# A change to a kernel

A Trainium2 kernel in raw Bass. Each change is traced through the code before it is run; then its result is given, and at the end why.

## The inputs

From the reference program:

~~~python
D_MODEL = 1024
BATCH = 1
SEQ = 256
DEPTH = 2
DEC_BATCH = 1
DEC_SEQ = 256
PAST_LEN = 128
N_MIXERS = 2
N_A_LAYERS = (DEPTH + 1) // 2
N_B_LAYERS = DEPTH // 2
N_HEADS = 4
HEAD_DIM = D_MODEL // N_HEADS
CHUNK = 128
N_GATE_COLS = 4 * N_HEADS
M_INIT = -1e30
HEAD_NORM_EPS = 1e-6
CONV_W = 3
N_EXPERTS = 16
N_GROUPS = 4
EXPERTS_PER_GROUP = N_EXPERTS // N_GROUPS
TOP_K = 2
D_EXPERT = 256
LN_EPS = 1e-5
ALPHA = (2.0 * DEPTH) ** 0.25
BETA = (8.0 * DEPTH) ** -0.25
kernel_name = "hybrid_mlstm_shortconv_grouped_moe_encoder"
F32 = jnp.float32
_drawn_inputs = setup_inputs
def setup_inputs(seed: int = 0) -> dict:
    key = jax.random.key(seed)
    ks = jax.random.split(key, 20)
    d = D_MODEL
    i_bias = _normal(ks[5], (N_A_LAYERS, 2, N_HEADS), 0.1)
    f_bias = jnp.linspace(3.0, 6.0, N_HEADS, dtype=F32)[None, None, :] + _normal(ks[6], (N_A_LAYERS, 2, N_HEADS), 0.1)
    b_gate = jnp.stack([i_bias, f_bias], axis=2).reshape(N_A_LAYERS, N_GATE_COLS)
    return {
        "x_prompt": _normal(ks[0], (BATCH, SEQ, d), 1.0),
        "x_sample": _normal(ks[1], (DEC_BATCH, DEC_SEQ, d), 1.0),
        "router_w": _normal(ks[2], (d, N_EXPERTS), d ** -0.5),
        "router_b": _normal(ks[3], (N_EXPERTS,), 0.01),
        "mlstm_w_in": _normal(ks[4], (N_A_LAYERS, d, 4 * d + N_GATE_COLS), d ** -0.5),
        "mlstm_b_gate": b_gate,
        "mlstm_norm_g": 1.0 + _normal(ks[7], (N_A_LAYERS, d), 0.02),
        "mlstm_w_out": _normal(ks[8], (N_A_LAYERS, d, d), BETA * d ** -0.5),
        "conv_w_in": _normal(ks[9], (N_B_LAYERS, d, 3 * d), d ** -0.5),
        "conv_w": _normal(ks[10], (N_B_LAYERS, CONV_W, d), CONV_W ** -0.5),
        "conv_w_out": _normal(ks[11], (N_B_LAYERS, d, d), BETA * d ** -0.5),
        "ln1_g": 1.0 + _normal(ks[12], (DEPTH, d), 0.02),
        "ln1_b": _normal(ks[13], (DEPTH, d), 0.02),
        "moe_w_gu": _normal(ks[14], (DEPTH, N_EXPERTS, d, 2 * D_EXPERT), d ** -0.5),
        "moe_w_down": _normal(ks[15], (DEPTH, N_EXPERTS, D_EXPERT, d), BETA * D_EXPERT ** -0.5),
        "ln2_g": 1.0 + _normal(ks[16], (DEPTH, d), 0.02),
        "ln2_b": _normal(ks[17], (DEPTH, d), 0.02),
    }
def setup_inputs(seed=0):
    import zlib
    import numpy as np
    out = dict(_drawn_inputs(seed))
    spreads = {}
    factors = {}
    for name, (base, spread) in spreads.items():
        noise = np.random.default_rng([zlib.crc32(name.encode()), seed]).standard_normal(out[name].shape)
        drawn = base * np.exp(spread * noise) if base else spread * noise
        out[name] = __import__('jax').numpy.asarray(drawn.astype(out[name].dtype))
    for name, factor in factors.items():
        out[name] = (out[name] * factor).astype(out[name].dtype)
    return out
~~~

## The kernel

This version passes the check below. Parts that the changes do not touch are left out, as marked.

~~~python
from contextlib import ExitStack
import concourse.bass as bass
from concourse import mybir
ALU = mybir.AluOpType
ACT = mybir.ActivationFunctionType
AX = mybir.AxisListType
F32 = mybir.dt.float32
F32R = mybir.dt.float32r
I32 = mybir.dt.int32
U32 = mybir.dt.uint32
P = 128
NO_ROW = 2048.0
NEG = -1e30
class Steps:
    def __init__(self, engine, sem):
        self.engine, self.sem, self.n, self.turn = engine, sem, 0, 0
# ... lines 17 to 19 left out
    def wait(self, but=0):
        self.engine.wait_ge(self.sem, self.turn + self.n - but)
    def loop(self, turn, per_turn):
        self.turn, self.before, self.per_turn = turn * per_turn, self.n, per_turn
    def end(self, turns):
        assert self.n - self.before == self.per_turn, (self.n - self.before, self.per_turn)
        self.turn, self.n = 0, self.before + turns * self.per_turn
def trunk(nc, x_prompt, x_sample, router_w, router_b, mlstm_w_in, mlstm_b_gate, mlstm_norm_g, mlstm_w_out,
          conv_w_in, conv_w, conv_w_out, ln1_g, ln1_b, moe_w_gu, moe_w_down, ln2_g, ln2_b,
          y_prompt, y_sample, PLACES=P):
    S = x_prompt.shape[1]
    D = x_prompt.shape[2]
    T = 2 * S
    NT = T // P
    KC = D // P
    E = moe_w_gu.shape[1]
    NG, GE = 4, E // 4
    FE = moe_w_down.shape[2]
    NH = mlstm_b_gate.shape[1] // 4
    HD = D // NH
# ... lines 40 to 44 left out
    CG = 512
    assert (S, D, NT, KC, NH, HD, FE) == (256, 1024, 4, 8, 4, 256, 256)
# ... lines 47 to 53 left out
    before = []
# ... lines 55 to 60 left out
    with ctx:
        def sb(name, shape, dt=F32):
            return ctx.enter_context(nc.sbuf_tensor(name, shape, dt))
        def sem(name):
            return ctx.enter_context(nc.semaphore(name))
        arena = sb("arena", [P, 28704])
        xt_hi = sb("xt_hi", [P, KC, T], F32R)
        xt_lo = sb("xt_lo", [P, KC, T], F32R)
        w_hi = sb("w_hi", [P, 2, UNIT], F32R)
        w_lo = sb("w_lo", [P, 2, UNIT], F32R)
        ln_g = sb("ln_g", [P, D])
        ln_b = sb("ln_b", [P, D])
        temp = sb("temp", [P, 3072])
        ident = sb("ident", [P, P])
        pick_head = sb("pick_head", [NH, NH, P])
        mask_fw, mask_bw = ln_b[:, 0:S], ln_b[:, S:2 * S]
# ... lines 77 to 89 stand in the diff
        eps_head = sb("eps_head", [P, 1])
        warm = sb("warm", [P, 2, 2])
        taps = sb("taps", [P, 3, KC])
        cols = sb("cols", [P, 2, 2, NT, NH])
# ... lines 94 to 107 left out
        top = sb("top", [P, 2, NT, E])
# ... lines 109 to 113 left out
        facts = sb("facts", [P, 2, NT, 2], F32R)
        shares = sb("shares", [P, 2, NT, 2], F32R)
# ... lines 116 to 121 left out
        ps = ctx.enter_context(nc.psum_tensor("ps", [P, 8, 512], F32))
        x_dram = [nc.dram_tensor(f"x_of_experts_{n}", (T, D), F32, kind="Internal").ap() for n in range(2)]
        y_dram = [nc.dram_tensor(f"expert_out_{n}", (2 * T, D), F32, kind="Internal").ap() for n in range(2)]
        def raw(slot):
            return arena[:, slot * UNIT:(slot + 1) * UNIT]
        def words(at, n):
            return arena[:, at:at + n]
# ... lines 129 to 146 left out
        of_flat = lambda a: a[:, :, :].rearrange("p c t -> p (c t)")
        xe_hi = of_flat(xt_hi)[:, 0:2048].rearrange("p (b c s) -> p b c s", b=2, c=KC)
        xe_lo = of_flat(xt_lo)[:, 0:2048].rearrange("p (b c s) -> p b c s", b=2, c=KC)
# ... lines 150 to 155 stand in the diff
        h_T = temp[:, 2048:2560].rearrange("p (b k s) -> p b k s", b=2, k=2)
        gate_w = temp[:, 2560:2688].rearrange("p (k n) -> p k n", k=KC)
        r_log, r_prob, r_key = (temp[:, 2560 + 64 * n:2624 + 64 * n] for n in range(3))
# ... lines 159 to 168 left out
        y_back = [raw(slot)[:, 0:D] for slot in (6, 7, 8, 11)]
# ... lines 170 to 180 left out
        s_raw = [sem(f"raw_loaded{s}") for s in range(RINGM)]
# ... lines 182 to 242 left out
        s_gm = sem("slot_gates_multiplied")
# ... lines 244 to 247 left out
        s_ghi = sem("gathered_hi_ready")
        s_glo = sem("gathered_lo_ready")
        s_silu = sem("silu_ready")
# ... lines 251 to 256 stand in the diff
        s_cev = sem("c_read")
        s_hev = sem("h_or_b_read")
        s_conv = sem("convolved_ready")
# ... lines 260 to 266 left out
        late = [{k: sem(f"late{n}_{k}") for k in (
            "w", "free", "oh", "gm", "tab", "ix", "gat", "tr", "xt", "gu", "silu", "h", "htr", "ht", "dn", "ye", "sca")}
            for n in range(2)]
        def raw_count(phase, u, turn=0):
            ring = phases[phase][0]
            return (turn + (before[phase][u % ring] + u // ring + 1)) * 16
# ... lines 273 to 284 left out
        def _(sp):
            x_tiles = [x_prompt[0, 0:P, :], x_prompt[0, P:S, :], x_sample[0, 0:P, :], x_sample[0, P:S, :]]
            def rows4(w, k0, c0):
                return w[k0 * P:(k0 + 4) * P, c0:c0 + CG].rearrange("(k p) n -> p k n", p=P)
            def load(slot, src, k):
                sp.dma_start(raw(slot).rearrange("p (k n) -> p k n", k=k), src).then_inc(s_raw[slot], 16)
            w_in, w_out, cw_in, cw_out = mlstm_w_in[0], mlstm_w_out[0], conv_w_in[0], conv_w_out[0]
            for t in range(NT):
                sp.dma_start(x_in[:, t, :], x_tiles[t]).then_inc(s_x[t], 16)
                if t == 0:
                    sp.dma_start(gate_w[:, :, :], w_in[:, 4 * D:4 * D + 16].rearrange("(k p) n -> p k n", p=P)
                                 ).then_inc(s_par, 16)
                    sp.dma_start(gate_b[:, :], mlstm_b_gate.rearrange("o n -> n o")).then_inc(s_par, 16)
            u = 0
            for half in range(2):
                for part in range(4):
                    for kh in range(2):
                        if u >= RING1:
                            sp.wait_ge(s_lo, u - RING1 + 1)
                        load(u % RING1, rows4(w_in, 4 * kh, part * D + half * CG), 4)
                        u += 1
            for half in range(2):
                for kh in range(2):
                    sp.wait_ge(s_lo, u - RING1 + 1)
                    load(u % RING1, rows4(w_out, 4 * kh, half * CG), 4)
# ... lines 310 to 312 left out
            def stores(call, targets, source, sem):
                for t in range(NT):
                    wait_x(sp, call, t)
                    sp.dma_start(targets[t], source[:, t, :]).then_inc(sem, 16)
            def expert_loads(layer, turn, first):
# ... lines 318 to 321 left out
                for j, k in (in_turn if first else later):
                    e = turn * 4 + j
                    u = 3 * j + k
                    if first and u in (9, 10):
                        if u == 9:
                            stores(2 * layer, tiles(x_dram[layer]), zn, s_st_x)
                            sp.wait_ge(s_st_x, 64 * (layer + 1))
                            sp.wait_ge(s_gat[0], 16 * (E // 2) * layer + 16)
                    elif first and layer == 0:
                        if u < RING1:
                            sp.wait_ge(s_lo, MIX1_UNITS - RING1 + 1 + u)
                        else:
                            sp.wait_ge(s_tr, 16)
                    elif first:
                        if u < RING2:
                            last = max(v for v in range(MIX2_UNITS) if v % RING2 == u)
                            sp.wait_ge(s_lo, SPLIT_CONV + last + 1)
                        else:
                            sp.wait_ge(s_glx, KC)
# ... lines 341 to 347 stand in the diff
                    else:
                        load(u, dn.rearrange("(k p) n -> p k n", p=P), 2)
            def late_loads(layer):
                L = late[layer]
                sp.wait_ge(s_routed, 1 + layer)
                n = sp.value_load(most[0:1, 0:1], min_val=0, max_val=T)
                with sp.If(n > PLACES):
                    sp.wait_ge(s_lo, SPLIT0[layer] + 2 * E)
                    sp.wait_ge(s_dn, 16 * layer + E)
                    for r in range(1, ROUNDS):
                        with sp.Fori(0, E) as e:
                            sp.wait_ge(L["free"], e + ((r - 1) * E + 1))
                            gu = moe_w_gu[layer, bass.ds(e, 1)].rearrange("o r n -> (o r) n")
                            dn = moe_w_down[layer, bass.ds(e, 1)].rearrange("o r n -> (o r) n")
                            for k in range(2):
                                sp.dma_start(raw(k).rearrange("p (k n) -> p k n", k=4), rows4(gu, 4 * k, 0)
                                             ).then_inc(L["w"], 16)
                            sp.dma_start(raw(2).rearrange("p (k n) -> p k n", k=2),
                                         dn.rearrange("(k p) n -> p k n", p=P)).then_inc(L["w"], 16)
                    sp.wait_ge(L["free"], E * (ROUNDS - 1) + 1)
                    sp.wait_ge(L["sca"], 16 * E * (ROUNDS - 1))
            def come_back(layer):
                sp.wait_ge(s_st_x, 64 * (layer + 1))
                sp.wait_ge(s_lo, SPLIT0[layer] + 2 * E)
                sp.dma_start(x_back, x_dram[layer].rearrange("(t p) d -> p t d", p=P)).then_inc(s_xb, 16)
                for b in range(2):
                    sp.wait_ge(s_sca[b], 16 * (E // 2) * (layer + 1))
                for t in range(NT):
                    row = T + t * P
                    sp.dma_start(y_back[t], y_dram[layer][row:row + P, :]).then_inc(s_yb[t][1], 16)
            expert_loads(0, 0, True)
            for turn in range(1, 4):
                expert_loads(0, turn, False)
            late_loads(0)
            order = [(cw_in, part * D + half * CG) for half in range(2) for part in (1, 2, 0)]
            order += [(cw_out, half * CG) for half in range(2)]
            def conv_load(u):
                w, c0 = order[u // 2]
                load(u % RING2, rows4(w, 4 * (u % 2), c0), 4)
            for u in range(RING2):
# ... lines 388 to 394 stand in the diff
                sp.wait_ge(s_lo, SPLIT_CONV + u - RING2 + 1)
                conv_load(u)
            expert_loads(1, 0, True)
            for turn in range(1, 4):
                expert_loads(1, turn, False)
# ... lines 400 to 402 left out
            sp.wait_ge(s_out, 64)
        @block.tensor
        def _(pe):
            def products(out, pairs, first, last):
                for n, (a, b) in enumerate(pairs):
                    ins = pe.matmul(out, a, b, start=first and n == 0, stop=last and n == 2)
# ... lines 409 to 425 left out
            def unit_features(s, kh, bank0, before_bank, count):
                for c in range(4):
                    before_bank(c)
                    for k in range(4):
                        w = slice(k * CG + c * P, k * CG + (c + 1) * P)
                        x = 4 * kh + k
                        ins = products(ps[:, bank0 + c, :],
                                       [(w_hi[:, s, w], xt_hi[:, x, :]), (w_hi[:, s, w], xt_lo[:, x, :]),
                                        (w_lo[:, s, w], xt_hi[:, x, :])],
# ... lines 435 to 439 left out
            def unit_tokens(s, kh, bank0, before_bank, count):
                for t in range(NT):
                    before_bank(t)
                    tok = slice(t * P, (t + 1) * P)
# ... lines 444 to 470 left out
            small_times(gate_w_hi, gate_w_lo, slice(0, T)).then_inc(s_gmm, 1)
# ... lines 472 to 497 left out
            for q, rows in enumerate((rows_a, rows_i)):
                for r in range(2):
                    for t in range(NT):
                        at = ((q * 2 + r) * NT + t) * NH
# ... lines 502 to 548 left out
            def out_projection(layer, first_unit, first_bank, chunks_ready=0):
                def part(half, kh, t):
                    tok = slice(t * P, (t + 1) * P)
                    for k in range(4):
                        w = slice(k * CG, (k + 1) * CG)
                        x = 4 * kh + k
                        ins = products(ps[:, 4 * half + t, :],
                                       [(xt_hi[:, x, tok], w_hi[:, kh, w]), (xt_hi[:, x, tok], w_lo[:, kh, w]),
                                        (xt_lo[:, x, tok], w_hi[:, kh, w])],
                                       kh == 0 and k == 0, kh == 1 and k == 3)
                    if t == 3:
                        ins.then_inc(s_hl, 1)
                    elif kh == 1:
                        ins.then_inc(s_bank, 1)
# ... lines 563 to 608 left out
            def router(layer):
# ... lines 610 to 624 left out
                ins.then_inc(s_gm, 1)
                spin(4, 5)
            def slot_table(facts_of, part, n):
                return pe.matmul(ps[:, 7, part * 2 * E:(part + 1) * 2 * E], one_hot[:, n, :],
                                 facts_of[:, n, :, :].rearrange("p e c -> p (e c)"), start=n == 0,
                                 stop=n == 2 * NT - 1)
            def slots(first):
                return chosen_pad[:, first:first + NT + 1, :].rearrange("p s e -> p (s e)")
            def experts(layer):
                c0 = E * layer
                def tokens_T(e, j):
                    pe.wait_ge(s_gat[j % 2], 16 * ((E // 2) * layer) + gathers(e, j))
                    if e >= 1:
                        pe.wait_ge(s_glo, e + c0)
# ... lines 639 to 642 left out
                def gate_up(e, j):
                    pe.wait_ge(s_glo, e + (c0 + 1))
                    if e >= 2:
                        pe.wait_ge(s_h, e + (c0 - 1))
                    for kh in range(2):
                        pe.wait_ge(s_lo, e * 2 + (SPLIT0[layer] + kh + 1))
                        b = j % 2
                        for k in range(4):
                            w = slice(k * CG, (k + 1) * CG)
# ... lines 652 to 657 left out
                def first_gate_up():
                    pe.wait_ge(s_ghi, c0 + 1)
                    for kh in range(2):
                        pe.wait_ge(s_lo, SPLIT0[layer] + kh + 1)
                        for k in range(4):
                            w, x = slice(k * CG, (k + 1) * CG), 4 * kh + k
                            pe.matmul(ps[:, 2, :], xe_hi[:, 0, x, :], w_hi[:, kh, w], start=x == 0, stop=False)
                            pe.matmul(ps[:, 2, :], xe_hi[:, 0, x, :], w_lo[:, kh, w], start=False, stop=False)
                        if kh == 0:
                            pe.wait_ge(s_glo, c0 + 1)
                        for k in range(4):
                            w, x = slice(k * CG, (k + 1) * CG), 4 * kh + k
                            ins = pe.matmul(ps[:, 2, :], xe_lo[:, 0, x, :], w_hi[:, kh, w], start=False,
                                            stop=x == KC - 1)
                        ins.then_inc(s_hl, 1)
# ... lines 673 to 693 stand in the diff
                def step(e, j, turn, left):
                    hidden_T(e, j)
                    if left > 2:
                        tokens_T(e + 2, (j + 2) % 4)
                    if left > 1:
                        gate_up(e + 1, (j + 1) % 4)
                    down(e, j, turn)
# ... lines 701 to 706 left out
            def late_experts(layer):
                L = late[layer]
                pe.wait_ge(s_routed, layer + 1)
                n = pe.value_load(most[0:1, 0:1], min_val=0, max_val=T)
                with pe.If(n > PLACES):
# ... lines 712 to 718 stand in the diff
                            ins = slot_table(gates, 1, m)
                        ins.then_inc(L["gm"], 1)
                        with pe.Fori(0, E) as e:
# ... lines 722 to 729 left out
                            for k in range(KC):
                                ins = pe.matmul(ps[:, 2, :], late_xT[:, k, :],
                                                raw(k // 4)[:, (k % 4) * CG:(k % 4 + 1) * CG],
# ... lines 733 to 740 left out
                            for half in range(2):
                                for k in range(2):
                                    ins = pe.matmul(ps[:, 5 + half, :], h_T[:, 0, k, :],
                                                    raw(2)[:, k * D + half * CG:k * D + (half + 1) * CG],
# ... lines 745 to 761 left out
            def request_features(kh, b, chunks):
                tok = slice(b * S, (b + 1) * S)
                for c in chunks:
                    for k in range(4):
                        w = slice(k * CG + c * P, k * CG + (c + 1) * P)
# ... lines 767 to 811 left out
        def _(act):
            def unit_hi(n, slot, loaded, parity):
                act.wait_ge(s_raw[slot], loaded)
                act.wait_ge(s_hl, n + 1)
                act.activation(w_hi[:, parity, :], raw(slot), ACT.Copy).then_inc(s_hi, 1)
            def halves_hi(stage, tiles=range(NT)):
                for t in tiles:
                    for half in range(2):
                        act.wait_ge(s_tr, 8 * stage + 2 * t + half + 1)
                        bank = 4 * half + t if stage < 3 else 4 + 2 * (t % 2) + half
                        act.activation(xt_hi[:, 4 * half:4 * half + 4, t * P:(t + 1) * P],
                                       ps[:, bank, :].rearrange("p (c s) -> p c s", c=4),
                                       ACT.Copy).then_inc(s_xth, 1)
# ... lines 825 to 849 left out
            act.activation(gate_w_hi[:, :, :], gate_w[:, :, :], ACT.Copy).then_inc(s_act, 1)
# ... lines 851 to 856 left out
            with act.Fori(0, 2) as half:
                for g in range(4):
# ... lines 859 to 861 left out
                    for c in range(4):
                        wait_bank(act, half * 4 + g, half * 8 + (2 * g + 1), c)
                        bank = ps[:, 4 * (g % 2) + c, :]
                        if g == 0:
                            dst = qT[:, bass.ds(half * 4 + c, 1), :].rearrange("p o t -> p (o t)")
                            act.activation(dst, bank, ACT.Copy).then_inc(s_free, 1)
                        elif g == 1:
                            dst = kT[:, bass.ds(half * 4 + c, 1), :].rearrange("p o t -> p (o t)")
                            act.activation(dst, bank, ACT.Copy, scale=HD ** -0.5).then_inc(s_free, 1)
                        elif g == 2:
                            act.activation(v_ext[:, c, bass.ds(half * 2, 2), 0:HD],
                                           bank.rearrange("p (h d) -> p h d", h=2), ACT.Copy).then_inc(s_free, 1)
                        else:
                            act.activation(o_sig[:, c, bass.ds(half * CG, CG)], bank, ACT.Sigmoid
                                           ).then_inc(s_free, 1)
                unit_hi(half * 8 + 9, 9 % RING1, raw_count(0, 9, half * 2), 1)
# ... lines 878 to 882 left out
            def forward_scale(hb):
                b, h = divmod(hb, NH)
                act.wait_ge(s_rec, hb + 1)
                for it in range(2):
                    act.activation(qT[:, 2 * h + it, b * S:(b + 1) * S], ps[:, 4 + it, 0:HD], ACT.Copy,
# ... lines 888 to 900 left out
            for n in (18, 19):
                unit_hi(n, n % RING1, raw_count(0, n), n % 2)
            mixer_norm(0)
            def experts(layer):
                c0 = E * layer
                def gathered_hi(e, j):
                    act.wait_ge(s_gtr, e + (c0 + 1))
                    act.activation(xe_hi[:, j % 2, :, :],
                                   ps[:, 0:2, :].rearrange("p b (c s) -> p (b c) s", c=4), ACT.Copy
                                   ).then_inc(s_ghi, 1)
                def silu(e, j):
                    act.wait_ge(s_hl, e * 2 + (SPLIT0[layer] + 2 + HL_CREDIT))
# ... lines 913 to 920 stand in the diff
                        act.wait_ge(s_gs, layer + 1)
                    if e >= 2:
                        act.wait_ge(s_sca[j % 2], (e - (j % 2)) * 8 + 16 * (E // 2) * layer)
                    act.activation(ye[:, j % 2, :], ps[:, 5:7, :].rearrange("p b n -> p (b n)"), ACT.Copy,
                                   scale=gate_slot[:, e:e + 1]).then_inc(s_ye, 1)
                def units(e, j, turn, kh):
                    unit_hi(e * 2 + (SPLIT0[layer] + kh), 3 * j + kh, raw_count(1 + 2 * layer, 3 * j + kh, turn), kh)
                def step(e, j, turn, left):
                    hidden_read(e, j)
                    if left > 2:
                        gathered_hi(e + 2, (j + 2) % 4)
                        units(e + 2, (j + 2) % 4, turn + (1 if j >= 2 else 0), 0)
                    if left > 1:
# ... lines 934 to 939 stand in the diff
                units(1, 1, 0, 0)
# ... lines 941 to 946 stand in the diff
                L = late[layer]
                act.wait_ge(s_routed, layer + 1)
                n = act.value_load(most[0:1, 0:1], min_val=0, max_val=T)
                with act.If(n > PLACES):
                    act.wait_ge(s_sca[0], 16 * (E // 2) * (layer + 1))
                    for r in range(1, ROUNDS):
                        with act.Fori(0, E) as e:
                            n = e + ((r - 1) * E + 1)
                            act.wait_ge(L["tr"], n)
                            act.activation(late_xT.rearrange("p c s -> p (c s)"),
                                           ps[:, 0:2, :].rearrange("p b n -> p (b n)"), ACT.Copy).then_inc(L["xt"], 1)
# ... lines 958 to 960 left out
                            act.activation(h_T[:, 0].rearrange("p k s -> p (k s)"), ps[:, 4, 0:2 * P], ACT.Copy
                                           ).then_inc(L["ht"], 1)
                            act.wait_ge(L["dn"], n)
                            act.activation(ye[:, 0, :], ps[:, 5:7, :].rearrange("p b n -> p (b n)"), ACT.Copy,
                                           scale=gate_cur[:, 0:1]).then_inc(L["ye"], 1)
                            act.wait_ge(L["sca"], n * 16)
            def scale_residual(call):
                act.wait_ge(s_xb, 16 * (call // 2 + 1))
                for t in range(NT):
                    act.activation(x_back[:, t, :], x_back[:, t, :], ACT.Copy, scale=ALPHA).then_inc(s_ax, 1)
            experts(0)
            late_experts(0)
            unit_hi(SPLIT_CONV, 0, raw_count(2, 0), 0)
            unit_hi(SPLIT_CONV + 1, 1, raw_count(2, 1), 1)
# ... lines 975 to 982 left out
            with act.Fori(0, 2) as half:
                for g in range(3):
                    for kh in range(2):
                        u = 2 * g + kh + 2
                        if u < 8:
                            unit_hi(half * 6 + (SPLIT_CONV + u), u % RING2, raw_count(2, u, half), kh)
                    if g == 0:
                        for c in range(4):
                            wait_bank(act, half * 3 + 10, half * 6 + (SPLIT_CONV + 1), c)
                            act.activation(c_T[:, c, :], ps[:, c, :], ACT.Copy).then_inc(s_cev, 1)
            for c in range(KC):
                act.wait_ge(s_conv, 4 * (c // 4 + 1))
                act.wait_ge(s_hl, SPLIT_CONV + 12 + HL_CREDIT)
                act.activation(xt_hi[:, c, :], g_T[:, c, :], ACT.Copy).then_inc(s_ghx, 1)
# ... lines 997 to 1005 left out
        def _(dve):
# ... lines 1007 to 1014 left out
            def half_lo(stage, t):
                for half in range(2):
# ... lines 1017 to 1019 left out
                    dve.tensor_tensor(xt_lo[:, 4 * half:4 * half + 4, t * P:(t + 1) * P],
                                      ps[:, bank, :].rearrange("p (c s) -> p c s", c=4),
                                      hb.bitcast(F32), ALU.subtract).then_inc(s_xtl, 1)
# ... lines 1023 to 1089 left out
            dve.tensor_tensor(rout_const[:, :, :], spread[:, 2:4, :],
                              rout_b[:, :].unsqueeze(1).to_broadcast([P, 2, E]), ALU.add).then_inc(s_rc, 1)
# ... lines 1092 to 1094 left out
            def along(rows, r, b):
                part = rows[:, r, b * S:(b + 1) * S]
# ... lines 1097 to 1110 left out
            dve.tensor_scalar(rows_l, rows_m, -1.0, None, ALU.mult).then_inc(s_rowsd, 1)
# ... lines 1112 to 1172 left out
            def request_out(b):
                dve.wait_ge(s_hstd, b + 1)
                do(dve.reciprocal(head_rstd[:, 4 * b:4 * b + 4, :], head_std[:, 4 * b:4 * b + 4, :]))
                for it in range(2):
                    t = 2 * b + it
                    for h in range(NH):
                        part = qT[:, 2 * h + it, b * S:(b + 1) * S]
# ... lines 1180 to 1184 left out
                    dve.tensor_tensor(o, o, qT[:, it:8:2, b * S:(b + 1) * S], ALU.mult).then_inc(s_y, 1)
# ... lines 1186 to 1199 left out
            def mixer_norm(layer, group, unit, slots):
                call = 2 * layer
                def summed(t, half):
# ... lines 1203 to 1205 left out
                    part = z[:, t, half * CG:(half + 1) * CG]
                    dve.scalar_tensor_tensor(out=part, in0=part, scalar=ALPHA, in1=ps[:, 4 * half + t, :],
                                             op0=ALU.mult, op1=ALU.add).then_inc(s_sum, 1)
                    dve.wait_ge(s_sum, 2 * NT * layer + NT * half + t + 1)
                    step_done(dve.bn_stats(stats[:, t, half, :], part))
                def centred(t):
# ... lines 1212 to 1217 left out
                    step_done(dve.scalar_tensor_tensor(out=zn[:, t, :], in0=z[:, t, :], scalar=mean_var[:, t, 0:1],
                                                       in1=ln_g[:, :], op0=ALU.subtract, op1=ALU.mult))
                    dve.wait_ge(s_std, NT * call + t + 1)
                    do(dve.reciprocal(rstd[:, t:t + 1], std[:, t:t + 1]))
                def scaled(t):
                    dve.scalar_tensor_tensor(out=zn[:, t, :], in0=zn[:, t, :], scalar=rstd[:, t:t + 1],
                                             in1=ln_b[:, :], op0=ALU.mult, op1=ALU.add
# ... lines 1225 to 1234 left out
                wide = lambda a, n: a.unsqueeze(2).to_broadcast(list(a.shape) + [n])
                per_token = lambda a: a.rearrange("p (t e) -> p t e", t=NT)
                dve.wait_ge(s_lg, NT * (layer + 1))
                do(dve.tensor_tensor(per_token(r_log), ps[:, 0:NT, 0:E], wide(rstd[:, :], E), ALU.mult))
                do(dve.tensor_tensor(per_token(r_log), per_token(r_log),
                                     rout_const[:, layer, :].unsqueeze(1).to_broadcast([P, NT, E]), ALU.add))
                do(dve.tensor_reduce(r_one[:, :], per_token(r_log), AX.X, ALU.max))
                dve.tensor_tensor(per_token(r_log), per_token(r_log), wide(r_one[:, :], E), ALU.subtract
                                  ).then_inc(s_rlog, 1)
                scaled(NT - 1)
            def expert_sum(call):
                def f(t):
                    for k in range(2):
# ... lines 1248 to 1253 stand in the diff
                in_order = group_first[:, :].unsqueeze(1).to_broadcast([P, NT * NG, GE])
                dve.wait_ge(s_rexp, layer + 1)
                g = groups(r_prob)
# ... lines 1257 to 1268 left out
                step_done(dve.tensor_tensor(groups(r_key), groups(r_key), in_order, ALU.mult))
# ... lines 1270 to 1282 left out
                step_done(dve.scalar_tensor_tensor(out=r_log, in0=r_tops[:, 0, :], scalar=-4.0, in1=r_prob,
                                                   op0=ALU.mult, op1=ALU.add))
                step_done.wait(but=1)
                step_done(dve.tensor_tensor(r_gkey.rearrange("p (t g) -> p t g", t=NT),
                                            r_gkey.rearrange("p (t g) -> p t g", t=NT),
                                            group_first[:, :].unsqueeze(1).to_broadcast([P, NT, NG]), ALU.mult))
# ... lines 1289 to 1293 left out
                step_done(dve.tensor_tensor(groups(r_key), groups(r_key), in_order, ALU.mult))
# ... lines 1295 to 1301 left out
                step_done(dve.tensor_tensor(r_gated[:, 0, :], r_first, r_group, ALU.mult))
                step_done(dve.tensor_tensor(r_gated[:, 1, :], r_second, r_group, ALU.mult))
# ... lines 1304 to 1307 left out
                                            r_gated.rearrange("p k (t g) -> p (k t) g", t=NT), AX.X, ALU.add))
                step_done.wait(but=1)
                for k in range(2):
                    step_done(dve.tensor_tensor(groups(top[:, k].rearrange("p t e -> p (t e)")),
# ... lines 1312 to 1324 stand in the diff
                step_done(dve.scalar_tensor_tensor(out=r_rank, in0=rank, scalar=1.0,
                                                   in1=top[:, :, :, :].rearrange("p k t e -> p k (t e)"),
                                                   op0=ALU.add, op1=ALU.mult))
                step_done.wait()
# ... lines 1329 to 1341 left out
                do(dve.tensor_tensor(gate_of[:, :, :], top_value[:, :, :],
                                     r_one[:, :].unsqueeze(1).to_broadcast([P, 2, NT]), ALU.mult))
                do(dve.tensor_copy(shares[:, :, :, 0], gate_of[:, :, :]))
                do(dve.tensor_tensor(shares[:, :, :, 1], gate_of[:, :, :], shares[:, :, :, 0].bitcast(F32),
                                     ALU.subtract))
                by_expert(gates, shares).then_inc(s_gv, 1)
                dve.wait_ge(s_gm, layer + 1)
                dve.tensor_reduce(gate_slot[:, :], ps[:, 7, 2 * E:4 * E].rearrange("p (e c) -> p e c", c=2), AX.X,
                                  ALU.add).then_inc(s_gs, 1)
            def experts(layer):
                c0 = E * layer
                def gathered_lo(e, j):
                    dve.wait_ge(s_ghi, e + (c0 + 1))
                    dve.tensor_tensor(xe_lo[:, j % 2, :, :], ps[:, 0:2, :].rearrange("p b (c s) -> p (b c) s", c=4),
                                      xe_hi[:, j % 2, :, :].bitcast(F32), ALU.subtract).then_inc(s_glo, 1)
                def hidden(e, j):
                    dve.wait_ge(s_silu, e + (c0 + 1))
                    if e >= 2:
                        dve.wait_ge(s_htr, e + (c0 - 1))
                    dve.tensor_tensor(h_tok[:, j % 2, :], ps[:, 2 + j % 2, FE:2 * FE], silu_g[:, j % 2, :], ALU.mult
# ... lines 1362 to 1368 stand in the diff
                    if left > 1:
# ... lines 1370 to 1375 stand in the diff
                gathered_lo(0, 0)
                units(1, 1, 0)
# ... lines 1378 to 1383 stand in the diff
                L = late[layer]
                dve.wait_ge(s_routed, layer + 1)
                n = dve.value_load(most[0:1, 0:1], min_val=0, max_val=T)
                with dve.If(n > PLACES):
# ... lines 1388 to 1393 stand in the diff
                                                    place[:, m // NT, m % NT:m % NT + 1], ALU.add, ALU.is_equal)
                        ins.then_inc(L["oh"], 1)
                        dve.wait_ge(L["gm"], r)
# ... lines 1397 to 1401 left out
                        with dve.Fori(0, E) as e:
# ... lines 1403 to 1406 left out
                            dve.tensor_tensor(h_tok[:, 0, :], ps[:, 2, FE:2 * FE], silu_g[:, 0, :], ALU.mult
# ... lines 1408 to 1420 left out
            with dve.Fori(0, 2) as half:
                step_done.loop(half, per_half)
                for g in range(3):
# ... lines 1424 to 1426 left out
                    for c in range(4):
                        if g == 1:
                            wait_bank(dve, half * 3 + 11, half * 6 + (SPLIT_CONV + 3), c)
                            dve.wait_ge(s_cev, half * 4 + (c + 1))
                            dve.tensor_tensor(u_T[:, c, :], ps[:, 4 + c, :], c_T[:, c, :], ALU.mult
                                              ).then_inc(s_hev, 1)
                        elif g == 2:
                            wait_bank(dve, half * 3 + 12, half * 6 + (SPLIT_CONV + 5), c)
                            dst = g_T[:, bass.ds(half * 4 + c, 1), :].rearrange("p o t -> p (o t)")
                            dve.tensor_tensor(dst, ps[:, c, :], conv_T[:, c, :], ALU.mult).then_inc(s_hev, 1)
# ... lines 1437 to 1461 left out
        def _(pool):
# ... lines 1463 to 1513 left out
            for t in range(NT):
                pool.tensor_tensor(o_sig[:, t, :], o_sig[:, t, :], ln_g[:, :], ALU.mult).then_inc(s_og, 1)
# ... lines 1516 to 1524 left out
            def experts(layer):
# ... lines 1526 to 1528 left out
                c0 = E * layer
                pool.wait_ge(s_ix, layer + 1)
                def gather(e, j):
                    if e >= 2:
                        pool.wait_ge(s_gtr, e + (c0 - 1))
# ... lines 1534 to 1536 left out
                def scatter(e, j):
                    pool.wait_ge(s_ye, e + (c0 + 1))
# ... lines 1539 to 1613 left out
~~~

## The check

Each version is built for the chip and then run in the instruction-level simulator with its race detector on. The run must end, and the outputs must be finite and agree with the reference within bounds. A version can fail by a data race, a semaphore race, a deadlock, NaN or inf, wrong values, a read of memory that it has not written, or a refusal by the build. The simulator fills memory that was never written with NaN and refuses most reads of bytes that still belong to an earlier tile.

## Change 1, to the kernel above

~~~diff
--- before.py
+++ after.py
@@ -77,13 +77,13 @@
         earlier = sb("earlier", [P, P], F32R)
         all_ones = sb("all_ones", [P, P], F32R)
         place_no = sb("place_no", [P, P])
-        gate_w_hi = sb("gate_w_hi", [P, KC, 16], F32R)
-        gate_w_lo = sb("gate_w_lo", [P, KC, 16], F32R)
         rout_w = sb("rout_w", [P, KC, E])
         norm_cols = sb("norm_cols", [P, 4, KC])
         rout_c = sb("rout_c", [P, 2, KC, E])
         rout_sums = sb("rout_sums", [P, 4, E])
         rout_const = sb("rout_const", [P, 2, E])
+        h_hi = sb("h_hi", [P, 2, P], F32R)
+        h_lo = sb("h_lo", [P, 2, P], F32R)
         gate_b = sb("gate_b", [16, 1])
         rout_b = sb("rout_b", [P, E])
         eps_ln = sb("eps_ln", [P, 1])
@@ -150,6 +150,8 @@
         one_hot = of_flat(xt_hi)[:, 2048:3072].rearrange("p (n s) -> p n s", n=2 * NT)
         values, gates = (of_flat(xt_lo)[:, at:at + 256].rearrange("p (n e c) -> p n e c", n=2 * NT, e=E)
                          for at in (2048, 2304))
+        dn_hi, dn_lo = (of_flat(a)[:, 2048:4096] for a in (xt_hi, xt_lo))
+        gate_w_hi, gate_w_lo = (of_flat(a)[:, 0:KC * 16].rearrange("p (k n) -> p k n", k=KC) for a in (h_hi, h_lo))
         zT = temp[:, 0:2048].rearrange("p (b c s) -> p b c s", b=2, c=KC)
         silu_g = temp[:, 1024:1536].rearrange("p (b f) -> p b f", b=2)
         h_tok = temp[:, 1536:2048].rearrange("p (b f) -> p b f", b=2)
@@ -251,6 +253,9 @@
         s_h = sem("hidden_ready")
         s_htr = sem("hidden_transposed")
         s_ht = sem("hidden_transposed_read")
+        s_hlo = sem("hidden_transposed_lo_ready")
+        s_dhi = sem("down_hi_ready")
+        s_dlo = sem("down_lo_ready")
         s_dn = sem("down_multiplied")
         s_ye = sem("expert_result_read")
         s_sca = [sem(f"scattered{b}") for b in range(2)]
@@ -341,7 +346,7 @@
                     elif k < 2:
                         sp.wait_ge(s_lo, turn * 8 + (split_phase - 8 + 2 * j + k + 1))
                     else:
-                        sp.wait_ge(s_dn, turn * 4 + (16 * layer - 4 + j + 1))
+                        sp.wait_ge(s_dlo, turn * 4 + (16 * layer - 4 + j + 1))
                     gu, dn = moe_w_gu[layer, e], moe_w_down[layer, e]
                     if k < 2:
                         load(u, rows4(gu, 4 * k, 0), 4)
@@ -388,7 +393,7 @@
                 if u % 3 < 2:
                     sp.wait_ge(s_lo, SPLIT0[0] + 2 * (12 + u // 3) + u % 3 + 1)
                 else:
-                    sp.wait_ge(s_dn, 12 + u // 3 + 1)
+                    sp.wait_ge(s_dlo, 12 + u // 3 + 1)
                 conv_load(u)
             come_back(0)
             for u in range(RING2, MIX2_UNITS):
@@ -673,21 +678,28 @@
                 def hidden_T(e, j):
                     pe.wait_ge(s_h, e + (c0 + 1))
                     if e >= 1:
-                        pe.wait_ge(s_ht, e + c0)
+                        pe.wait_ge(s_hlo, e + c0)
                     for k in range(2):
                         ins = pe.transpose(ps[:, 4, k * P:(k + 1) * P], h_tok[:, j % 2, k * P:(k + 1) * P],
                                            ident[:, :])
                     ins.then_inc(s_htr, 1)
                 def down(e, j, turn):
                     pe.wait_ge(s_ht, e + (c0 + 1))
-                    pe.wait_ge(s_raw[3 * j + 2], raw_count(1 + 2 * layer, 3 * j + 2, turn))
+                    pe.wait_ge(s_dhi, e + (c0 + 1))
                     if e >= 1:
                         pe.wait_ge(s_ye, e + c0)
-                    for half in range(2):
-                        for k in range(2):
-                            ins = pe.matmul(ps[:, 5 + half, :], h_T[:, j % 2, k, :],
-                                            raw(3 * j + 2)[:, k * D + half * CG:k * D + (half + 1) * CG],
-                                            start=k == 0, stop=k == 1)
+                    def part(a, w, first, last):
+                        for half in range(2):
+                            for k in range(2):
+                                at = slice(k * D + half * CG, k * D + (half + 1) * CG)
+                                ins = pe.matmul(ps[:, 5 + half, :], a[:, k, :], w[:, at], start=first and k == 0,
+                                                stop=last and k == 1)
+                        return ins
+                    part(h_hi, dn_hi, True, False)
+                    pe.wait_ge(s_hlo, e + (c0 + 1))
+                    part(h_lo, dn_hi, False, False)
+                    pe.wait_ge(s_dlo, e + (c0 + 1))
+                    ins = part(h_hi, dn_lo, False, True)
                     ins.then_inc(s_dn, 1)
                 def gathers(e, j):
                     return (e - (j % 2)) * 8 + 16
@@ -712,7 +724,7 @@
                     pe.wait_ge(s_ye, E * layer + E)
                     pe.nop().then_inc(L["free"], 1)
                     for r in range(1, ROUNDS):
-                        pe.wait_ge(L["oh"], r)
+                        pe.wait_ge(L["oh"], 1 + r)
                         for m in range(2 * NT):
                             ins = slot_table(values, 0, m)
                         for m in range(2 * NT):
@@ -913,8 +925,15 @@
                     act.activation(silu_g[:, j % 2, :], ps[:, 2 + j % 2, 0:FE], ACT.Silu).then_inc(s_silu, 1)
                 def hidden_read(e, j):
                     act.wait_ge(s_htr, e + (c0 + 1))
-                    act.activation(h_T[:, j % 2].rearrange("p k s -> p (k s)"), ps[:, 4, 0:2 * P], ACT.Copy
+                    act.activation(h_hi[:, :, :].rearrange("p k s -> p (k s)"), ps[:, 4, 0:2 * P], ACT.Copy
                                    ).then_inc(s_ht, 1)
+                def down_hi(e, j, turn):
+                    act.wait_ge(s_raw[3 * j + 2], raw_count(1 + 2 * layer, 3 * j + 2, turn))
+                    if e == 0:
+                        act.wait_ge(s_gm, layer + 1)
+                    else:
+                        act.wait_ge(s_dn, e + c0)
+                    act.activation(dn_hi, raw(3 * j + 2), ACT.Copy).then_inc(s_dhi, 1)
                 def result_read(e, j):
                     act.wait_ge(s_dn, e + (c0 + 1))
                     if e == 0:
@@ -934,6 +953,8 @@
                         silu(e + 1, (j + 1) % 4)
                     if left > 2:
                         units(e + 2, (j + 2) % 4, turn + (1 if j >= 2 else 0), 1)
+                    if left > 1:
+                        down_hi(e + 1, (j + 1) % 4, turn + (1 if j == 3 else 0))
                     result_read(e, j)
                 act.activation(warm[:, layer, 1:2], eps_ln[:, :], ACT.Silu)
                 gathered_hi(0, 0)
@@ -941,6 +962,7 @@
                 silu(0, 0)
                 gathered_hi(1, 1)
                 units(1, 1, 0, 1)
+                down_hi(0, 0, 0)
                 for e in range(E):
                     step(e, e % 4, e // 4, E - e)
             def late_experts(layer):
@@ -1248,6 +1270,13 @@
                         dve.wait_ge(s_yb[t][k], 16 * (call // 2 + 1))
                     do(dve.tensor_tensor(z[:, t, :], y_back[t], x_back[:, t, :], ALU.add))
                 return f
+            def by_expert(out, of_token):
+                shape = [P, 2 * NT, E, 2]
+                return dve.tensor_tensor(
+                    out[:, :, :, :],
+                    top[:, :, :, :].rearrange("p k t e -> p (k t) e").unsqueeze(3).to_broadcast(shape),
+                    of_token[:, :, :, :].rearrange("p k t c -> p (k t) c").bitcast(F32).unsqueeze(2).to_broadcast(
+                        shape), ALU.mult)
             def choose(layer):
                 wide = lambda a, n: a.unsqueeze(2).to_broadcast(list(a.shape) + [n])
                 groups = lambda a: a.rearrange("p (g e) -> p g e", e=GE)
@@ -1312,13 +1341,6 @@
                                                 groups(r_tops[:, k, :]), wide(r_group, GE), ALU.mult))
                 step_done.wait()
                 dve.tensor_tensor(chosen, top[:, 0], top[:, 1], ALU.add).then_inc(s_chosen, 1)
-                def by_expert(out, of_token):
-                    shape = [P, 2 * NT, E, 2]
-                    return dve.tensor_tensor(
-                        out[:, :, :, :],
-                        top[:, :, :, :].rearrange("p k t e -> p (k t) e").unsqueeze(3).to_broadcast(shape),
-                        of_token[:, :, :, :].rearrange("p k t c -> p (k t) c").bitcast(F32).unsqueeze(2).to_broadcast(
-                            shape), ALU.mult)
                 step_done(by_expert(values, facts))
                 dve.wait_ge(s_rank, layer + 1)
                 rank = ps[:, 4, 0:NT * E].unsqueeze(1).to_broadcast([P, 2, NT * E])
@@ -1362,7 +1384,16 @@
                                       ).then_inc(s_h, 1)
                 def units(e, j, kh):
                     unit_lo(e * 2 + (SPLIT0[layer] + kh), 3 * j + kh, kh)
+                def down_lo(e, j):
+                    dve.wait_ge(s_dhi, e + (c0 + 1))
+                    dve.tensor_tensor(dn_lo, raw(3 * j + 2), dn_hi.bitcast(F32), ALU.subtract).then_inc(s_dlo, 1)
+                def hidden_lo(e):
+                    dve.wait_ge(s_ht, e + (c0 + 1))
+                    dve.tensor_tensor(h_lo[:, :, :].rearrange("p k s -> p (k s)"), ps[:, 4, 0:2 * P],
+                                      h_hi[:, :, :].rearrange("p k s -> p (k s)").bitcast(F32), ALU.subtract
+                                      ).then_inc(s_hlo, 1)
                 def step(e, j, left):
+                    hidden_lo(e)
                     if left > 2:
                         gathered_lo(e + 2, (j + 2) % 4)
                         units(e + 2, (j + 2) % 4, 0)
@@ -1370,6 +1401,8 @@
                         hidden(e + 1, (j + 1) % 4)
                     if left > 2:
                         units(e + 2, (j + 2) % 4, 1)
+                    if left > 1:
+                        down_lo(e + 1, (j + 1) % 4)
                 dve.wait_ge(s_gi, layer + 1)
                 units(0, 0, 0)
                 units(0, 0, 1)
@@ -1378,6 +1411,7 @@
                 hidden(0, 0)
                 gathered_lo(1, 1)
                 units(1, 1, 1)
+                down_lo(0, 0)
                 for e in range(E):
                     step(e, e % 4, E - e)
             def late_experts(layer):
@@ -1388,6 +1422,8 @@
                     dve.wait_ge(s_ye, E * layer + E)
                     dve.wait_ge(s_sca[0], 16 * (E // 2) * (layer + 1))
                     dve.wait_ge(s_sca[1], 16 * (E // 2) * (layer + 1))
+                    step_done(by_expert(values, facts))
+                    by_expert(gates, shares).then_inc(L["oh"], 1)
                     for r in range(1, ROUNDS):
                         for m in range(2 * NT):
                             ins = dve.tensor_scalar(one_hot[:, m, :], place_no[:, :], float(r * PLACES),
~~~

### Trace

1. Hunks in order.
 - Tensors: `gate_w_hi`, `gate_w_lo` [P,8,16] leave; `h_hi`, `h_lo` [P,2,128] F32R arrive.
 - Views: `dn_hi`, `dn_lo` over words 2048:4096 of `xt_hi`, `xt_lo`; the gate weights become views of `h_hi`, `h_lo`.
 - Semaphores: `s_hlo`, `s_dhi`, `s_dlo`.
 - SP: two waits for down slots move from `s_dn` to `s_dlo`.
 - PE: `hidden_T` waits `s_hlo`; `down` becomes three groups of products in banks 5 and 6; the late wait on `L["oh"]` becomes `1 + r`.
 - ACT: `hidden_read` writes `h_hi`; `down_hi` is added.
 - DVE: `by_expert` moves outward; `down_lo` and `hidden_lo` are added; the late block rebuilds `values` and `gates`, the first under `step_done`.

2. Space and operands. The tensors grow by 2*256 - 2*128 = 256 words, 1024 bytes per partition. Printed large ones: 28704*4 = 114816, four split buffers of 16384 = 65536, `ln_g` and `ln_b` 8192, `temp` 12288, together 200832. `ident` 512, `pick_head` 2048, three more [P,128] 1536, the new pair 2048 and the router tensors 512+128+1024+256+128 give 209024. The printed small ones add about 1.1 KB, near 210100. The Trainium skill's SBUF page gives about 208 KiB usable, 212992. Several tensors are left out, so the total cannot be formed; a small build risk remains. `dn_hi` is 2048 words, equal to a down slot of 2*1024. Both matmul operands are F32R, and each output is 512 fp32, one bank.

3. Do the gate-weight views have their writer? `act.activation(gate_w_hi[:, :, :], gate_w[:, :, :], ACT.Copy)` still writes the hi part under that name. The view is 8*16 = 128 of 256 words. PE reads it up to `s_gmm`, in the first mixer; `h_hi` is first written after expert 0's transpose, later on PE's queue. The overlap closes.

4. Does `dn_hi` destroy `one_hot` too early? `one_hot` is words 2048:3072 of `xt_hi`; `values` and `gates` are 2048:2560 of `xt_lo`. `down_hi(0,0,0)` waits `s_gm` at `layer + 1`, incremented on the last gate-table matmul. The Trainium skill's TensorE page says matmuls complete in program order, so the value table is done too. `down_lo(0,0)` follows `s_dhi` = c0+1, and so `s_gm`. `xe_hi`, `xe_lo` occupy words 0:2048. No overlap survives.

5. Reuse at e = 5, layer 0. ACT step 4 calls `down_hi(5, ...)`, which waits `s_dn` 5, set by `down(4)`; that last part reads `dn_lo` and follows all `dn_hi` reads. DVE `down_lo(5)` waits `s_dhi` 6, behind the same point. `h_hi` for e = 5 follows ACT's `result_read(4)` with `s_dn` 5. `hidden_lo(5)` waits `s_ht` 6. PE `hidden_T(5)` waits `s_hlo` 5, so bank 4 is no longer being read for expert 4. ACT and DVE read bank 4 in turn through `s_ht`. These accesses are ordered.

6. Can the new waits form a cycle? At e = 0, PE `down(0)` needs `s_ht` 1, `s_dhi` 1, `s_hlo` 1 and `s_dlo` 1. `down_hi(0)` and `down_lo(0)` stand before the steps; `hidden_read(0)` and `hidden_lo(0)` open step 0. Then ACT `down_hi(1)` waits `s_dn` 1, already possible, and DVE `down_lo(1)` follows. At e = 15 `left` is 1, so no sixteenth successor is prepared; `s_dhi` and `s_dlo` reach 16 from the preamble plus fifteen steps. No cycle here.

7. SP slots. For turn 1, j = 0, layer 0 the wait is `s_dlo` 4+(-4+0+1) = 1, expert 0's slot read by DVE, after ACT by `s_dhi`. For turn 3, j = 3: 12-4+4 = 12, expert 11. The conv load u = 2 waits 13, expert 12. `come_back` waits both full scatter counts, which lie beyond every down product. These close.

8. Late block when taken. DVE waits `s_ye` 16*layer+16 before overwriting `dn_lo` with `values` and `gates`. The rebuilt `gates` increments `L["oh"]` to 1, and round r's last one-hot makes it 1+r, the new PE value. The counts agree, and `by_expert` is now in scope.

9. What happens when the late block is skipped? The new line `step_done(by_expert(values, facts))` sits inside `with dve.If(n > PLACES):`. `Steps` holds a Python number `n`, and `wait` uses `self.turn + self.n - but`. The call's body is left out, but the uses and `end`'s assertion that `self.n - self.before` equals `per_turn` show that each call counts one increment at build time. A skipped branch does not perform it. The late block's other printed increments use `L[...]`, waited on only inside the conditional.

10. Is the branch skipped? PLACES = 128. The printed router multiplies by `r_group` and keeps `r_first` and `r_second`, so 512 tokens make 1024 choices over 16 experts, a mean of 64. Weights are drawn symmetrically and `router_b` has scale 0.01. Reaching more than 128 on one expert needs twice the mean; with near-independent tokens the spread is about 8. `most` almost certainly stays at or below 128.

11. Follow the skip. Let the counter be N before `late_experts(0)`. Python leaves it at N+1; the semaphore holds N. The next user is the sum of the two experts' results: `do(dve.tensor_tensor(z[:, t, :], y_back[t], x_back[:, t, :], ALU.add))`. `do` is not printed; its use for dependent chains fits a step followed by a wait. It then asks for N+2 while only N+1 increments exist. Even if `do` counted separately, the next `step_done.wait()` in the layer 1 `choose` is short by one. No other printed line supplies it; DVE blocks for ever, and PE, ACT and SP block behind it.

12. Weighing. The expert pipeline, aliases and slot counts close. The conditional increment counted unconditionally fails whenever the overflow branch is skipped, which the inputs make nearly certain; it is met just after layer 0's experts. The unseen space total is a lesser build risk. The forecast is a hang.

Verdict before the run: it deadlocks (chance of passing: 8 in 100).

### Result

The version deadlocked.

~~~text
DeadlockException: Deadlock detected!
simulate(): machine quiescent with 55 timeline(s) still parked — deadlock:
  core 0 I-2768: parked on SemWait { wait: SyncWait { sync_type: semaphore, id: 166, ant_name: Some("x_tile_ready"), wait_mode: sem_ge_imm, wait_value: Some(4), wait_reg: None }, receive_overhead_ns: 29 }
  core 0 I-2785: parked on De
~~~

## Trying a fix

Steps 9 and 11 found the likely fault, the skipped increment of `step_done`. The message shows `I-2768` waiting for `x_tile_ready` to reach 4, likely behind the Vector queue; its text is cut at `I-2785`. `L["oh"]` already counts the rebuild, so the shared counter need not.

~~~diff
--- before.py
+++ after.py
@@ -1423,5 +1423,5 @@
                     dve.wait_ge(s_sca[0], 16 * (E // 2) * (layer + 1))
                     dve.wait_ge(s_sca[1], 16 * (E // 2) * (layer + 1))
-                    step_done(by_expert(values, facts))
+                    by_expert(values, facts)
                     by_expert(gates, shares).then_inc(L["oh"], 1)
                     for r in range(1, ROUNDS):
~~~

The shared counter no longer includes an increment that a skipped branch omits. When the branch is taken, `gates` follows `values` on the one Vector queue, and its `L["oh"]` increment covers both, as the last one-hot does for its loop. The PE wait of `1 + r` stays right. The remaining risk is that the cut message hides a stall before the late block, or that layer 1 shows a second fault. Chance of passing: 70 in 100.

The patched version passed the check.

The pass confirms that the unbalanced `step_done` increment was the fault; the patched version was not run on a chip. The patch cures it and gives up no overlap and no part of the change. Calling `x_tile_ready` a wait behind the Vector queue guessed at left-out lines, and the pass does not settle it. The inputs very likely skip the branch, so the rebuilt tables and their single increment of `L["oh"]` are likely untested.

## Why change 1 failed

A build-time count agrees with its semaphore when every counted increment is performed exactly as often as it is counted, and no uncounted one is. The rule comes from the code's own bookkeeping: `wait` asks for `self.turn + self.n - but`, and tracing a conditional body raises `n` whether or not the branch is entered. Before the change, the printed late increments went to `L[...]`, whose printed waits stand inside conditionals on the same `n > PLACES`.

The Trainium skill's page on debugging hangs lists unsatisfiable semaphore waits as a cause, so a chip skipping the branch would hang too (not run).

The trace in hindsight. The forecast was right. Step 9 decided it, and step 11 carried it to a wait. Step 9 rests on the left-out body of the `Steps` call, step 11's "N+2" on the unprinted `do`, and step 10's spread on a guess about the routing. The printed part of the message does not name the wait in step 11. The result settles step 2's space doubt, since the program was built and ran. The patched version keeps the expert pipeline unchanged and passed, so the simulator found no race or deadlock in it on that run. Step 8's taken branch is likely untested.

To carry over. When an instruction added inside a run-time conditional increments a semaphore whose expected value is counted in Python, check that every wait whose expected value includes that increment runs only when the branch is taken, or that the skipped path adds the same count.
